# A change to a kernel

A Trainium2 kernel in raw Bass. Each change is traced through the code before it is run; then its result is given, and at the end why.

## The inputs

From the reference program:

~~~python
D_MODEL = 1024
BATCH = 1
SEQ = 256
DEPTH = 2
N_MIXERS = 2
N_DIFF = (DEPTH + 1) // 2
N_RET = DEPTH // 2
DA_HEADS = 8
DA_HEAD_DIM = 64
DA_V_DIM = 2 * DA_HEAD_DIM
Q_BLOCK = 128
RET_HEADS = 4
RET_DK = 256
RET_DV = 512
RET_CHUNK = 128
N_EXPERTS = 64
TOP_K = 8
N_GROUPS = 8
TOPK_GROUPS = 4
EXPERT_FF = 256
SHARED_FF = 256
ROUTED_SCALE = 2.5
DISPATCH_BLOCK = 128
EPS = 1e-6
kernel_name = "hybrid_diffattn_retnet_moe_adaln"
_drawn_inputs = setup_inputs
def setup_inputs(seed: int = 0) -> dict:
    key = jax.random.key(seed)
    ks = jax.random.split(key, 25)
    D, F, SF, E = D_MODEL, EXPERT_FF, SHARED_FF, N_EXPERTS
    nrm = lambda k, shape, s: jax.random.normal(k, shape, jnp.float32) * s
    gain = lambda k, shape: 1.0 + 0.02 * jax.random.normal(k, shape, jnp.float32)
    ret_in = 2 * RET_HEADS * RET_DK + 2 * RET_HEADS * RET_DV
    return {
        "x": nrm(ks[0], (BATCH, SEQ, D), 1.0),
        "c": nrm(ks[1], (BATCH, D), 1.0),
        "norm_mix": gain(ks[2], (DEPTH, D)),
        "norm_ffn": gain(ks[3], (DEPTH, D)),
        "ada_w": nrm(ks[4], (DEPTH, D, 6 * D), 0.5 * D ** -0.5),
        "ada_b": nrm(ks[5], (DEPTH, 6 * D), 0.02),
        "da_w_in": nrm(ks[6], (N_DIFF, D, 6 * DA_HEADS * DA_HEAD_DIM), D ** -0.5),
        "da_w_out": nrm(ks[7], (N_DIFF, DA_HEADS * DA_V_DIM, D), (DA_HEADS * DA_V_DIM) ** -0.5),
        "da_lq1": nrm(ks[8], (N_DIFF, DA_HEAD_DIM), 0.1),
        "da_lk1": nrm(ks[9], (N_DIFF, DA_HEAD_DIM), 0.1),
        "da_lq2": nrm(ks[10], (N_DIFF, DA_HEAD_DIM), 0.1),
        "da_lk2": nrm(ks[11], (N_DIFF, DA_HEAD_DIM), 0.1),
        "da_subln": gain(ks[12], (N_DIFF, DA_V_DIM)),
        "ret_w_in": nrm(ks[13], (N_RET, D, ret_in), D ** -0.5),
        "ret_w_out": nrm(ks[14], (N_RET, RET_HEADS * RET_DV, D), (RET_HEADS * RET_DV) ** -0.5),
        "ret_gn": gain(ks[15], (N_RET, RET_HEADS * RET_DV)),
        "router_w": nrm(ks[16], (DEPTH, D, E), D ** -0.5),
        "router_b": nrm(ks[17], (DEPTH, E), 0.01),
        "exp_w1": nrm(ks[18], (DEPTH, E, D, F), D ** -0.5),
        "exp_w3": nrm(ks[19], (DEPTH, E, D, F), D ** -0.5),
        "exp_w2": nrm(ks[20], (DEPTH, E, F, D), F ** -0.5),
        "sh_w1": nrm(ks[21], (DEPTH, D, SF), D ** -0.5),
        "sh_w3": nrm(ks[22], (DEPTH, D, SF), D ** -0.5),
        "sh_w2": nrm(ks[23], (DEPTH, SF, D), SF ** -0.5),
        "final_norm": gain(ks[24], (D,)),
    }
def setup_inputs(seed=0):
    import zlib
    import numpy as np
    out = dict(_drawn_inputs(seed))
    spreads = {}
    factors = {'da_lk1': 4.382, 'da_lq2': 4.776, 'ret_gn': 6.727, 'final_norm': 2.847}
    for name, (base, spread) in spreads.items():
        noise = np.random.default_rng([zlib.crc32(name.encode()), seed]).standard_normal(out[name].shape)
        drawn = base * np.exp(spread * noise) if base else spread * noise
        out[name] = __import__('jax').numpy.asarray(drawn.astype(out[name].dtype))
    for name, factor in factors.items():
        out[name] = (out[name] * factor).astype(out[name].dtype)
    return out
~~~

## The kernel

This version passes the check below. Parts that the changes do not touch are left out, as marked.

~~~python
import math
from contextlib import ExitStack
import concourse.bass as bass
from concourse import mybir
F32 = mybir.dt.float32
BF16 = mybir.dt.bfloat16
F32R = mybir.dt.float32r
I32 = mybir.dt.int32
ALU = mybir.AluOpType
ACT = mybir.ActivationFunctionType
AX_X = mybir.AxisListType.X
P = 128
EPS = 1e-6
RING = 12
TW = 2048
SLOTS = 64
DA_HEADS, DA_DH = 8, 64
RET_HEADS, RET_DK = 4, 256
GROUPS, TOPG, TOPK = 8, 4, 8
ROUTED_SCALE = 2.5
FAR = 1e30
FIRST = 65536.0
LATER = [(0, 2), (0, 3), (0, 4), (1, 0), (1, 1), (1, 3), (1, 4), (0, 5), (1, 2), (1, 5)]
BESIDE = {3: 0, 6: 1, 9: 2, 10: 3}
MIX0 = [kind * 4 + part for part in range(4) for kind in range(3)]
def plan_stream():
    later = [[("ada", l, 4 * s + q) for q in range(4)] for l, s in LATER]
    order = [("ada", 0, i) for i in range(8)]
    for i in range(12):
        order.append(("mix_in", 0, i))
        if i in BESIDE:
            order += later[BESIDE[i]]
    order += sum(later[4:7], [])
    order += [("mix_out", 0, i) for i in range(4)] + later[7]
    order += [("shared", 0, i) for i in range(3)] + [("pad",)]
    moe = {0: len(order)}
    order += [("expert", 0, i) for i in range(132)]
    order += later[8] + [("mix_in", 1, i) for i in range(24)] + [("mix_out", 1, i) for i in range(8)] + later[9]
    order += [("shared", 1, i) for i in range(3)] + [("pad",)]
    moe[1] = len(order)
    order += [("expert", 1, i) for i in range(132)]
    return order, moe
def trunk(nc, x, c, norm_mix, norm_ffn, ada_w, ada_b, da_w_in, da_w_out, da_lq1, da_lk1, da_lq2, da_lk2,
          da_subln, ret_w_in, ret_w_out, ret_gn, router_w, router_b, exp_w1, exp_w3, exp_w2,
          sh_w1, sh_w3, sh_w2, final_norm, out):
    _, T, D = x.shape
    TC, KD = T // P, D // P
    E = router_w.shape[2]
    PAIRS = E // 2
    STEPS = PAIRS // 2
    BIG_RANKS = ((0, 2, 0), (2, 5, 8), (5, 6, 4), (6, 10, 14), (10, 11, 6), (11, STEPS, 22))
    NH = D // 512
    LAM_INIT = 0.8 - 0.6 * math.exp(-0.3 * 0)
    DEPTH = 2
    DA_ITEMS = 2 * DA_HEADS
    order, MOE0 = plan_stream()
    where = {key: n for n, key in enumerate(order) if key[0] != "pad"}
    loads = [sum(1 for m in range(n % RING, n + 1, RING) if order[m][0] != "pad") for n in range(len(order))]
    assert all(MOE0[l] % 2 == 0 for l in range(DEPTH))
    with ExitStack() as ctx:
        def sb(name, shape, dt=F32):
            return ctx.enter_context(nc.sbuf_tensor(name, shape, dt))
        def sb2(name, width):
            with nc.sbuf_tensor(name + "_r", [P, width], F32R) as as_f32r:
                pass
            return sb(name, [P, width]), as_f32r
        def sem(name):
            return ctx.enter_context(nc.semaphore(name))
        ring, ring_r = zip(*(sb2(f"ring{i}", 2 * TW) for i in range(RING // 2)))
        X = sb("X", [P, TC, D])
# ... lines 71 to 89 left out
        before = sb("before", [P, GROUPS, GROUPS])
# ... lines 91 to 108 left out
        banks = [ctx.enter_context(nc.psum_tensor(f"bank{i}", [P, 512], F32)) for i in range(8)]
        mod_dram = nc.dram_tensor("mod_dram", [DEPTH, 6, D], F32, kind="Internal").ap()
# ... lines 111 to 118 left out
        raw2_1 = arena[:, 2304:2560]
# ... lines 120 to 144 left out
        def high_of(key):
            kind, l, i = key
            return first_high[i] if (kind, l) == ("mix_in", 1) and i < 3 else high[kind, l][i % 2]
# ... lines 148 to 154 left out
        S = arena_r[:, 5120:5376]
# ... lines 156 to 209 left out
        ada_done, bank_rows_read, rows_ready, row0_ready = (
            sem(n) for n in ("ada_done", "bank_rows_read", "rows_ready", "row0_ready"))
# ... lines 212 to 218 left out
        proj_done, proj_out = sem("proj_done"), sem("proj_out")
# ... lines 220 to 225 left out
        decay_arg, decay_exp, decay_ready = sem("decay_arg"), sem("decay_exp"), sem("decay_ready")
        out_done, first_rows_out, x_new = sem("out_done"), sem("first_rows_out"), sem("x_new")
        part_hi, rest_ready, part_mid, parts_ready = (sem(n) for n in ("part_hi", "rest_ready", "part_mid", "parts_ready"))
        scoresT_ready, weights_ready = sem("scoresT_ready"), sem("weights_ready")
# ... lines 230 to 233 left out
        U = [{n: sem(f"{n}{l}") for n in (
# ... lines 235 to 241 left out
        def tile_src(key):
            kind, l, i = key
            if kind == "ada":
                s, q = i // 4, i % 4
                return ada_w[l].rearrange("(p k) n -> p k n", k=KD)[:, 2 * q:2 * q + 2, s * D:(s + 1) * D]
            if kind == "mix_in":
                w, at = (da_w_in[0], MIX0[i]) if l == 0 else (ret_w_in[0], i)
                return w.rearrange("(p k) n -> p k n", k=KD)[:, :, at * 256:(at + 1) * 256]
            if kind == "mix_out":
                w = (da_w_out if l == 0 else ret_w_out)[0]
                return w[i * 256:(i + 1) * 256, :].rearrange("(b p) n -> p b n", p=P)
            w = (sh_w1, sh_w3, sh_w2)[i][l]
            return w.rearrange("(p k) n -> p k n", k=KD) if i < 2 else w.rearrange("(p b) n -> p b n", b=2)
        def slot(n):
            return ring[n % RING // 2][:, (n % 2) * TW:(n % 2 + 1) * TW]
        def slot_r(n):
            return ring_r[n % RING // 2][:, (n % 2) * TW:(n % 2 + 1) * TW]
        def tile_in(n):
            return slot(n).rearrange("p (k n) -> p k n", k=KD)
        def tile_out(n):
            return slot(n).rearrange("p (b n) -> p b n", b=2)
        def arrived(eng, n):
            eng.wait_ge(landed[n % RING], 16 * loads[n])
        turns = [("proj", i) for i in range(3)]
        for i in range(3, 12):
            turns.append(("proj", i))
            if i in BESIDE:
                turns.append(("ada", BESIDE[i]))
        turns += [("ada", k) for k in range(4, 7)]
        proj0_bank = {i: banks[7 * (n % 2)] for n, (kind, i) in enumerate(turns) if kind == "proj"}
        proj1_bank = {i: banks[3 + ((i + 1) % 4 if i < 16 else (i + 1) % 2)] for i in range(24)}
        ada_bank = {k: banks[7 * (n % 2)] for n, (kind, k) in enumerate(turns) if kind == "ada"}
        ada_bank.update({7: banks[4], 8: banks[3], 9: banks[4]})
        split = [("mix_in", 0, i) for i in range(12)] + [("mix_out", 0, i) for i in range(4)] + [("shared", 0, i) for i in range(2)]
        split += [("mix_in", 1, i) for i in range(24)] + [("mix_out", 1, i) for i in range(8)] + [("shared", 1, i) for i in range(2)]
        def parts_of(key):
            hi, lo = high_of(key), slot_r(where[key])
            if key[0] == "mix_out":
                return [a.rearrange("p (b n) -> p b n", b=2) for a in (hi, lo)]
            return [a.rearrange("p (k n) -> p k n", k=KD) for a in (hi, lo)]
        oT_bank = [banks[i] for i in (1, 2, 3, 0)]
        def early(t):
            return t.rearrange("p (c h) -> p c h", c=TC)[:, :, 0:DA_HEADS - 2]
        def last_heads(t):
            return t.rearrange("p (c h) -> p c h", c=TC)[:, :, DA_HEADS - 2:DA_HEADS]
        yT_bank = [banks[(1, 2, 7)[n % 3]] for n in range(2 * RET_HEADS)]
        block = ctx.enter_context(nc.Block())
        @block.sync
        def _(sp):
            def load(n, src):
                out_rows = order[n][0] in ("mix_out", "ada") or order[n][0:3:2] == ("shared", 2)
                sp.dma_start(tile_out(n) if out_rows else tile_in(n), src).then_inc(landed[n % RING], 16)
            def load_expert(l, buf, t, pair):
                w = (exp_w1, exp_w3, exp_w1, exp_w3, exp_w2, exp_w2)[t][l][bass.ds(pair[(0, 0, 1, 1, 0, 1)[t]], 1), :, :]
                place, done = (slot(MOE0[l] + 6 * buf + t), landed[(MOE0[l] + 6 * buf + t) % RING]) if buf < 2 else (third[t], third_in[t])
                if t < 4:
                    sp.dma_start(place.rearrange("p (k n) -> p k n", k=KD), w.rearrange("o (p k) n -> p (o k) n", k=KD)
                                 ).then_inc(done, 16)
                else:
                    sp.dma_start(place.rearrange("p (b n) -> p b n", b=2), w.rearrange("o (p b) n -> p (o b) n", b=2)
                                 ).then_inc(done, 16)
            def chosen_pair(first):
                return [sp.value_load(expert_at[0:1, bass.ds(first + j, 1)], min_val=0, max_val=E - 1) for j in range(2)]
            units = [sp.alloc_register(f"sp_units{l}") for l in range(DEPTH)]
            def passes_of(l, q):
                sp.reg_add(units[l], units[l], sp.value_load(npass[0:1, bass.ds(q, 1)], min_val=1, max_val=8))
            def pair_used(l, t, q):
                if t == 0:
                    passes_of(l, q)
                if t in (0, 4):
                    sp.wait_ge(U[l]["up_done" if t == 0 else "down1"], sp.snap(units[l], min_val=1, max_val=255))
            at = 0
            for l in range(DEPTH):
                for n in range(at, MOE0[l] + RING):
                    m = n - RING
                    if m >= 0 and order[m][0] == "expert":
                        pair_used(l - 1, (n - at) % 6, PAIRS - 2 + (n - at) // 6)
                    if order[n][0] == "pad":
                        continue
                    if m >= 0 and order[m][0] != "expert":
                        sp.wait_ge(tiles_used, sum(order[i][0] != "expert" for i in range(m + 1)))
                    if n < MOE0[l]:
                        load(n, tile_src(order[n]))
                    else:
                        t = n - MOE0[l]
# ... lines 327 to 352 left out
        def _(pool):
            steps = [0]
            def step(ins):
                ins.then_inc(pool_step, 1)
                steps[0] += 1
                pool.wait_ge(pool_step, steps[0])
# ... lines 359 to 405 left out
            def store_rows(l, first, count, ready):
                pool.wait_ge(rows_ready, ready)
                rows = (browA if (l, first) == (0, 2) else row5 if (l, first) == (0, 5) else row2_1 if (l, first) == (1, 2)
                        else row5_1 if (l, first) == (1, 5) else browB[:, first:first + count, :])
                for q in range(4):
                    pool.dma_start(mod_dram[l, first:first + count].rearrange("s (q n) -> q s n", q=4)[q:q + 1],
                                   rows[32 * q:32 * q + 1, :, :]).then_inc(rows_stored, 16)
            def spread(l, s, done):
                pool.dma_start(gains[:, s, :], mod_dram[l, s:s + 1, :].broadcast_to([P, D])).then_inc(done, 16)
            def turn_mods(l, first):
                pool.dma_start(mod_T[:, l, first:first + 2, :],
                               mod_dram[l, first:first + 2].rearrange("s (p k) -> p s k", k=KD)
                               ).then_inc(mod_T_in[2 * l + first // 3], 16)
# ... lines 419 to 455 left out
            for l in range(DEPTH):
# ... lines 457 to 466 left out
                if l == 1:
                    pool.wait_ge(x_new, 6)
                    pool.dma_start(gains[:, 4, :], final_norm.rearrange("(a d) -> a d", a=1).broadcast_to([P, D])
                                   ).then_inc(last_gain, 16)
# ... lines 471 to 503 left out
                if l == 0:
                    pool.wait_ge(routed_done, 2)
                    for q in range(4):
                        pool.dma_start(row2_1[32 * q:32 * q + 1, 0, :], ada_b[1:2, 2 * D + 256 * q:2 * D + 256 * (q + 1)]
                                       ).then_inc(row2_1_in, 16)
                    pool.wait_ge(bank_rows_read, 9)
                    pool.wait_ge(row2_1_in, 16 * 4)
                    nc.gpsimd.tensor_tensor(row2_1[:, 0, :], raw2_1, row2_1[:, 0, :], ALU.add).then_inc(rows_ready, 1)
                    store_rows(1, 2, 1, 9)
                    pool.wait_ge(x_new, 4)
                    for q in range(4):
                        pool.dma_start(row5_1[32 * q:32 * q + 1, 0, :], ada_b[1:2, 5 * D + 256 * q:5 * D + 256 * (q + 1)]
# ... lines 516 to 519 left out
        def _(act):
# ... lines 521 to 523 left out
            nc.scalar.activation(cs[:, :], cT[:, :], ACT.Silu).then_inc(c_silu, 1)
            def release(k):
                act.sem_inc(tiles_used, k)
            norms = [0]
            def load_root_table():
                nc.scalar.activation(lexp[:, 0:1], ident[:, 0:1], ACT.Sqrt)
            def norm_stats():
                n = norms[0]
                if n in (2, 4):
                    load_root_table()
                for tc in range(TC):
                    if n == 0:
                        act.wait_ge(x_in, 16)
                    else:
                        act.wait_ge(x_new, TC * (n - 1) + tc + 1)
                    nc.scalar.activation(h[:, tc, :], X[:, tc, :], ACT.Square, accum_out=ss[:, tc:tc + 1]
                                         ).then_inc(sumsq, 1)
                    if n == 0:
                        act.wait_ge(eps_set, 1)
                    act.wait_ge(sumsq, TC * n + tc + 1)
                    nc.scalar.activation(rs[:, tc:tc + 1], ss[:, tc:tc + 1], ACT.Sqrt, scale=1.0 / D, bias=eps[:, 0:1]).then_inc(root, 1)
                    if n == 2 and tc == 0:
                        act.wait_ge(ada_done, 2 + 8 + 1)
                        nc.scalar.copy(raw2_1, ada_bank[8][:, 0:256]).then_inc(bank_rows_read, 1)
                        release(4)
                norms[0] += 1
            def evict_hT():
                n = norms[0] - 1
                by_act, by_dve = ((0, 2, 3), (1,)) if n == 0 else ((0, 2), (1, 3))
                def evict(m):
                    act.wait_ge(h_turned, 4 * n + m + 1)
                    for kk in range(2):
                        k = 2 * m + kk
                        ins = nc.scalar.activation(hT_full[:, k, :], banks[m][:, T * kk:T * kk + T], ACT.Identity,
                                                   scale=mod_T[:, n // 2, 3 * (n % 2) + 1, k:k + 1],
                                                   bias=mod_T[:, n // 2, 3 * (n % 2), k:k + 1])
                    ins.then_inc(hT_act, 1)
                def round_high(m):
                    if m in by_act:
                        act.wait_ge(hT_act, (2 * n + 1 if n else 0) + by_act.index(m) + 1)
                    else:
                        act.wait_ge(hT_dve, (2 * n - 1 if n else 0) + by_dve.index(m) + 1)
                    nc.scalar.copy(hT_hi[:, 2 * m:2 * m + 2, :], hT_full[:, 2 * m:2 * m + 2, :]).then_inc(hT_rounded, 1)
                act.wait_ge(mod_T_in[n], 1 if n == 0 else 16)
                evict(0)
                round_high(0)
                evict(2)
                round_high(1)
                if n == 0:
                    evict(3)
                round_high(2)
                round_high(3)
            def round_w(*key):
                if key in split:
                    arrived(act, where[key])
                    nc.scalar.copy(high_of(key), slot(where[key])).then_inc(w_hi, 1)
            norm_stats()
            for hd in range(RET_HEADS):
# ... lines 582 to 584 left out
            for s in range(2):
                act.wait_ge(ada_done, s + 1)
                release(4)
            proj = [0]
            def evict_proj(dst, func=None):
                act.wait_ge(proj_done, proj[0] + 1)
                bank = proj0_bank[proj[0]] if proj[0] < 12 else proj1_bank[proj[0] - 12]
                src = bank[:, :].rearrange("p (m t) -> p m t", m=2)
                if func is None:
                    nc.scalar.copy(dst, src).then_inc(proj_out, 1)
                else:
                    nc.scalar.activation(dst, src, func).then_inc(proj_out, 1)
                proj[0] += 1
                release(1)
            def mixer_out(l, i):
                act.wait_ge(out_done, (0 if l == 0 else 4) + i + 1)
                release(1)
                round_w("mix_out", l, i + 2)
            def round_rw(l):
                act.wait_ge(late_consts_in, 16 * 5)
                act.wait_ge(rows_stored, 192)
                nc.scalar.copy(rw_hi, rw[:, :, :]).then_inc(rw_rounded, 1)
            def moe(l):
                norm_stats()
                round_w("shared", l, 1)
                nc.scalar.activation(lexp[:, 0:1], ident[:, 0:1], ACT.Sigmoid)
                release_ada(7 if l == 0 else 9)
                evict_hT()
                def part_high(tc):
                    nc.scalar.copy(parts[:, tc, 0, :], h[:, tc, :]).then_inc(part_hi, 1)
                part_high(0)
                act.wait_ge(logits_done, l + 1)
                nc.scalar.activation(scoreT, banks[0][:, 0:T], ACT.Sigmoid).then_inc(scoresT_ready, 1)
                part_high(1)
                nc.scalar.activation(lexp[:, 0:1], ident[:, 0:1], ACT.Silu)
                act.wait_ge(sh_up, l + 1)
                nc.scalar.activation(sg, banks[0][:, :], ACT.Silu).then_inc(sh_silu, 1)
                release(2)
                for tc in range(TC):
                    act.wait_ge(rest_ready, TC * l + tc + 1)
                    nc.scalar.copy(parts[:, tc, 1, :], h[:, tc, :]).then_inc(part_mid, 1)
                act.wait_ge(sh_down, l + 1)
                release(MOE0[l] - where["shared", l, 2])
                act.wait_ge(route_ready, l + 1)
                u = U[l]
                unit = act.alloc_register(f"act_unit{l}")
                act.reg_mov(unit, 0)
                with act.Fori(0, STEPS) as it:
                    for kind in range(2):
                        n = act.value_load(npass[0:1, bass.ds(it * 2 + kind, 1)], min_val=1, max_val=(4, 8)[kind])
                        F = (256, P)[kind]
                        with act.Fori(0, n):
                            g = act.snap(unit, min_val=0, max_val=254)
                            act.wait_ge(u["gathered"], g * 2 + 1)
                            for k in range(4):
                                to, got = xg[:, k, :], banks[2][:, P * k:P * k + P]
                                if kind == 1:
                                    to = to.rearrange("p (b n) -> p b n", b=2)
                                    got = banks[2][:, P * k:P * k + SLOTS].unsqueeze(1).to_broadcast([P, 2, SLOTS])
                                ins = nc.scalar.activation(to, got, ACT.Identity,
                                                           scale=mod_T[:, l, 4, k:k + 1], bias=mod_T[:, l, 3, k:k + 1])
                                if k % 2:
                                    ins.then_inc(u["xg_lo"], 1)
                            act.wait_ge(u["up_done"], g + 1)
                            nc.scalar.activation(sg[:, 0:F], banks[1][:, 0:F], ACT.Silu).then_inc(u["silu_done"], 1)
                            act.wait_ge(u["eh_turned"], g + 1)
                            nc.scalar.copy(ehT[:, 0:F // P, :], banks[2][:, 0:F].rearrange("p (b n) -> p b n", n=P)
                                           ).then_inc(u["ehT_ready"], 1)
                            for hf in range(NH):
                                act.wait_ge(u[f"down{hf}"], g + 1)
                                nc.scalar.copy(y[:, 0, 512 * hf:512 * hf + 512], banks[hf][:, :]).then_inc(u["y_hi"], 1)
                            act.reg_add(unit, unit, 1)
            def evict_aT(n):
                act.wait_ge(a_turned, n + 1)
                W = P * (1 + n % 2)
                nc.scalar.copy(da_aT[:, n % 2, 0:1 + n % 2, :], banks[5 + n % 2][:, 0:W].rearrange("p (b q) -> p b q", q=P)
                               ).then_inc(aT_ready, 1)
            def square_o(n):
                act.wait_ge(o_ready, n + 1)
                if n >= 2:
                    act.wait_ge(o_sumsq, n - 1)
                nc.scalar.activation(da_junk[:, n % 2, :], da_o[:, n % 2, n // 2, :], ACT.Square,
                                     accum_out=ss[:, DA_HEADS * (n % 2) + n // 2:DA_HEADS * (n % 2) + n // 2 + 1]
                                     ).then_inc(o_sumsq, 1)
# ... lines 669 to 673 left out
            def evict_proj0(i):
                part = i // 3
                evict_proj((qT[:, 2 * part:2 * part + 2, :], kT[:, 2 * part:2 * part + 2, :],
                            da_v[:, :, 256 * part:256 * (part + 1)])[i % 3])
                if i + 2 < 12:
                    round_w("mix_in", 0, i + 2)
            def exps(n):
                W = P * (1 + n % 2)
                act.wait_ge(s_ready, n + 1)
                for m in range(2):
                    nc.scalar.activation(da_s[:, n % 2, m, 0:W], da_s[:, n % 2, m, 0:W], ACT.Exp, scale=0.125,
                                         bias=soft[:, 0, n, m:m + 1], accum_out=soft[:, 1, n, m:m + 1]).then_inc(exp_done, 1)
            def release_ada(k):
                act.wait_ge(ada_done, 2 + k + 1)
                release(4)
            evict_proj0(0)
# ... lines 690 to 718 left out
            def evict_oT(m):
                act.wait_ge(o_turned, m + 1)
                nc.scalar.activation(oT_full_at[0][:, 512 * m:512 * m + 512], oT_bank[m][:, :], ACT.Copy, scale=subs[:, 0:1]
                                     ).then_inc(oT_full, 1)
            def round_oT(m):
                act.wait_ge(oT_full, m + 1)
                nc.scalar.copy(da_oT[:, 512 * m:512 * m + 512], oT_full_at[0][:, 512 * m:512 * m + 512]).then_inc(oT_hi, 1)
            evict_aT(13)
            exps(15)
# ... lines 728 to 733 left out
            square_o(13)
            round_w("mix_out", 0, 0)
            evict_aT(15)
            evict_oT(0)
# ... lines 738 to 742 left out
            square_o(15)
            round_w("mix_out", 0, 1)
            evict_oT(2)
            round_oT(2)
            act.wait_ge(o_meansq, 2)
            nc.scalar.activation(last_heads(rs), last_heads(ss), ACT.Sqrt).then_inc(o_root, 1)
            mixer_out(0, 0)
            evict_oT(3)
            round_oT(3)
            mixer_out(0, 1)
            round_rw(0)
            mixer_out(0, 2)
            round_w("shared", 0, 0)
            mixer_out(0, 3)
            moe(0)
            round_w("mix_in", 1, 0)
            norm_stats()
            evict_hT()
            round_w("mix_in", 1, 1)
            def evict_proj1(i):
                if i < 4:
                    evict_proj(qT[:, 2 * i:2 * i + 2, :])
                elif i < 8:
                    if i == 4:
                        act.wait_ge(rows_stored, 320)
                    evict_proj(kT[:, 2 * (i - 4):2 * (i - 4) + 2, :])
                elif i < 16:
                    evict_proj(ret_v[:, :, 256 * (i - 8):256 * (i - 7)])
                else:
                    evict_proj(ret_sg[:, 2 * (i - 16):2 * (i - 16) + 2, :], ACT.Silu)
                round_w("mix_in", 1, i + 2)
            def keep_head(hd):
                for qb in range(TC):
                    n = 2 * hd + qb
                    act.wait_ge(pv_done, DA_ITEMS + n + 1)
                    if n >= 1:
                        act.wait_ge(o_sumsq, DA_ITEMS + n)
                    nc.scalar.activation(ret_junk, banks[5 + qb][:, :], ACT.Square, accum_out=ss[:, n:n + 1]).then_inc(o_sumsq, 1)
                    nc.scalar.copy(ret_o[:, qb, hd, :], banks[5 + qb][:, :]).then_inc(o_ready, 1)
            def round_yT(hd):
                act.wait_ge(oT_full, 4 + 4 * (hd + 1))
                nc.scalar.copy(ret_yT[:, :, hd, :], oT_full_at[1][:, 1024 * hd:1024 * hd + 1024].rearrange("p (c d) -> p c d", c=2)
                               ).then_inc(oT_hi, 1)
            for i in range(16):
# ... lines 787 to 802 left out
            evict_proj1(22)
            round_w("mix_out", 1, 0)
            evict_proj1(23)
            round_w("mix_out", 1, 1)
            for i in range(2):
                mixer_out(1, i)
            round_yT(3)
            for i in range(2, 7):
                mixer_out(1, i)
                if i == 5:
                    round_rw(1)
            load_root_table()
            round_w("shared", 1, 0)
            mixer_out(1, 7)
            moe(1)
            norm_stats()
            for tc in range(TC):
                act.wait_ge(h_ready, 2 * 4 + tc + 1)
                act.dma_start(out[0, P * tc:P * (tc + 1), :], h[:, tc, :]).then_inc(written, 16)
            act.wait_ge(written, 16 * TC)
        @block.tensor
        def _(pe):
            def ada(l, s, bank):
                tiles = [where["ada", l, 4 * s + q] for q in range(4)]
                for k in range(KD):
                    if k % 2 == 0:
                        arrived(pe, tiles[k // 2])
                    for q in range(4):
                        ins = nc.tensor.matmul(bank[32 * q:32 * q + 32, :],
                                               cb[:, k, :], tile_out(tiles[k // 2])[:, k % 2, 256 * q:256 * q + 256],
                                               start=(k == 0), stop=(k == KD - 1))
                ins.then_inc(ada_done, 1)
            norms = [0]
            def turn_h():
                for tc in range(TC):
                    pe.wait_ge(h_ready, TC * norms[0] + tc + 1)
                    for m in range(4):
                        for kk in range(2):
                            ins = nc.tensor.transpose(
                                banks[m][:, T * kk + P * tc:T * kk + P * tc + P],
                                h[:, tc, P * (2 * m + kk):P * (2 * m + kk + 1)], ident[:, :])
                        if tc == TC - 1:
                            ins.then_inc(h_turned, 1)
                norms[0] += 1
            def hT_there(k):
                if k % 2 == 0:
                    pe.wait_ge(hT_split, 4 * (norms[0] - 1) + k // 2 + 1)
            def product(out, a, b, first, last):
                for i, (x1, x2) in enumerate(((0, 0), (0, 1), (1, 0))):
                    ins = nc.tensor.matmul(out, a[x1], b[x2], start=(first and i == 0), stop=(last and i == 2),
                                           skip_group_check=True)
                return ins
            def w_there(*key):
                pe.wait_ge(w_lo, split.index(key) + 1)
            hTs = (hT_hi, hT_lo)
            proj = [0]
            def project_half(l, i, m, bank, token_major):
                ws = parts_of(("mix_in", l, i))
                for k in range(KD):
                    if i == 0 and m == 0:
                        hT_there(k)
                    if token_major:
                        a, b = [x[:, k, P * m:P * m + P] for x in hTs], [w[:, k, :] for w in ws]
                    else:
                        a, b = [w[:, k, P * m:P * m + P] for w in ws], [x[:, k, :] for x in hTs]
                    ins = product(bank[:, 256 * m:256 * m + 256], a, b, k == 0, k == KD - 1)
                return ins
            def project(l, i, token_major):
                w_there("mix_in", l, i)
                if proj[0] >= 16:
                    pe.wait_ge(proj_out, proj[0] - 3)
                bank = proj1_bank[i]
                project_half(l, i, 0, bank, token_major)
                project_half(l, i, 1, bank, token_major).then_inc(proj_done, 1)
                proj[0] += 1
            def mix_out(l, i, tiles, src):
                w_there("mix_out", l, i)
                ws = parts_of(("mix_out", l, i))
                pe.wait_ge(oT_split, (i + 1 if l == 0 else 4 + i // 2 + 1))
                if i < tiles - 1:
# ... lines 883 to 885 left out
                for b, tc in blocks:
                    for hf in range(NH):
                        ins = product(banks[4 + NH * tc + hf][:, :], src(2 * i + b, tc),
                                      [w[:, b, 512 * hf:512 * hf + 512] for w in ws], i == 0 and b == 0,
                                      i == tiles - 1 and b == 1)
                    if i == tiles - 1 and b == 1 and tc == 0:
                        ins.then_inc(first_rows_out, 1)
                ins.then_inc(out_done, 1)
            def da_oT_of(ch, tc):
                return [x[:, T * ch + P * tc:T * ch + P * tc + P] for x in (da_oT, oT_lo[0])]
            def ret_yT_of(ch, tc):
                at = T * (ch % 2) + P * tc
                return [ret_yT[:, ch // 2 % 2, ch // 4, at:at + P], oT_lo[1][:, T * ch + P * tc:T * ch + P * tc + P]]
            def moe(l):
                k = (7, 9)[l]
                pe.wait_ge(x_new, 4 * l + 1)
                ada(*LATER[k], ada_bank[k][:, 0:256])
                turn_h()
# ... lines 904 to 951 left out
                def combine(tc, last=False):
                    for hf in range(NH):
                        for r in range(2):
                            ins = nc.tensor.matmul(banks[4 + NH * tc + hf][:, :], S[:, P * tc:P * tc + P],
                                                   y[:, r, 512 * hf:512 * hf + 512], start=False, stop=(last and r == 1),
                                                   skip_group_check=True)
                    return ins
# ... lines 959 to 962 left out
                def step_of(it, nth):
                    for kind in range(2):
# ... lines 965 to 974 left out
                        W = P // len(lanes)
                        def arrived_now(t):
                            if p % 3 < 2:
                                pe.wait_ge(landed[(t0 + t) % RING], it * 32 + 16 * loads[t0 + t])
                            else:
                                pe.wait_ge(third_in[t], it * 32 + 16 * (10 * l + p // 3 + 1))
# ... lines 981 to 1065 left out
            def bank_read(n):
                if n >= 0:
                    kind, i = turns[n]
                    pe.wait_ge(proj_out if kind == "proj" else bank_rows_read, i + 1)
            def later(k):
                bank_read(turns.index(("ada", k)) - 2)
                ada(*LATER[k], ada_bank[k][:, 0:256])
            def first_half(i):
                w_there("mix_in", 0, i)
                bank_read(turns.index(("proj", i)) - 2)
                project_half(0, i, 0, proj0_bank[i], i % 3 == 2)
            def second_half(i):
                project_half(0, i, 1, proj0_bank[i], i % 3 == 2).then_inc(proj_done, 1)
                proj[0] += 1
            def scores(n):
                hd, qb = n // 2, n % 2
                pe.wait_ge(proj_out, 3 * (n // 4) + 2)
                if n >= 2:
                    pe.wait_ge(s_ready, n - 1)
                for m in range(2):
                    ins = nc.tensor.matmul(banks[1 + 2 * (n % 2) + m][:, 0:P * (1 + qb)],
                                           qT[64 * m:64 * m + 64, hd, P * qb:P * qb + P],
                                           kT[64 * m:64 * m + 64, hd, 0:P * (1 + qb)], start=True, stop=True)
                ins.then_inc(scored, 1)
            def turn_a(n):
                pe.wait_ge(a_ready, n + 1)
                if n >= 2:
                    pe.wait_ge(o_ready, n - 1)
                for kb in range(1 + n % 2):
                    ins = nc.tensor.transpose(banks[5 + n % 2][:, P * kb:P * kb + P], da_a[:, n % 2, P * kb:P * kb + P], ident[:, :])
                ins.then_inc(a_turned, 1)
            def attend(n):
                hd, qb = n // 2, n % 2
                pe.wait_ge(aT_ready, n + 1)
                pe.wait_ge(proj_out, 3 * (n // 4) + 3)
                for kb in range(1 + qb):
                    ins = nc.tensor.matmul(banks[5 + n % 2][:, T:T + P], da_aT[:, n % 2, kb, :], da_v[:, kb, P * hd:P * hd + P],
                                           start=(kb == 0), stop=(kb == qb))
                ins.then_inc(pv_done, 1)
# ... lines 1105 to 1111 left out
            for part in range(3):
# ... lines 1113 to 1119 left out
                scores(n + 3)
                later(part)
                first_half(i + 1)
                attend(n + 1)
                second_half(i + 1)
                turn_a(n + 2)
                if part == 2:
                    later(3)
                first_half(i + 2)
                attend(n + 2)
# ... lines 1130 to 1135 left out
            scores(14)
            later(4)
            attend(12)
            turn_a(13)
            scores(15)
            later(5)
            attend(13)
            turn_a(14)
            later(6)
            attend(14)
            def turn_o(m):
                for hh in range(2):
                    for tc in range(TC):
                        ins = nc.tensor.transpose(oT_bank[m][:, T * hh + P * tc:T * hh + P * tc + P], da_o[:, tc, 2 * m + hh, :],
                                                  ident[:, :])
                ins.then_inc(o_turned, 1)
            pe.wait_ge(s_ready, DA_ITEMS)
            pe.wait_ge(o_normed, 1)
            turn_o(0)
            turn_a(15)
            turn_o(1)
            turn_o(2)
            attend(15)
            pe.wait_ge(o_ready, DA_ITEMS)
            pe.wait_ge(bank_rows_read, 7)
            for i in range(4):
                mix_out(0, i, 4, da_oT_of)
                if i == 0:
                    pe.wait_ge(o_normed, 2)
                    turn_o(3)
            moe(0)
            ada(*LATER[8], ada_bank[8][:, 0:256])
            pe.wait_ge(bank_rows_read, 9)
            turn_h()
            for i in range(16):
                project(1, i, token_major=(i >= 8))
            def gate_half(j, m):
                i = 16 + j
                if m == 0:
                    w_there("mix_in", 1, i)
                    pe.wait_ge(proj_out, 12 + i - 1)
                project_half(1, i, m, proj1_bank[i], False)
            def gate_tile(j):
                gate_half(j, 0)
                gate_end(j)
            def gate_end(j):
                project_half(1, 16 + j, 1, proj1_bank[16 + j], False).then_inc(proj_done, 1)
                proj[0] += 1
            def ret_scores(hd):
                if hd >= 1:
                    pe.wait_ge(s_ready, DA_ITEMS + hd)
                for kk in range(2):
                    nc.tensor.matmul(banks[0][:, 0:T], kT[:, 2 * hd + kk, 0:P], qT[:, 2 * hd + kk, :], start=(kk == 0), stop=(kk == 1))
                for kk in range(2):
                    ins = nc.tensor.matmul(banks[0][:, T:T + P], kT[:, 2 * hd + kk, P:T], qT[:, 2 * hd + kk, P:T],
                                           start=(kk == 0), stop=(kk == 1))
                ins.then_inc(scored, 1)
            def ret_attend(hd):
                pe.wait_ge(s_ready, DA_ITEMS + hd + 1)
                v = [ret_v[:, jb, 512 * hd:512 * hd + 512] for jb in range(2)]
                if hd == 0:
                    pe.wait_ge(proj_out, 28)
                else:
                    pe.wait_ge(o_ready, DA_ITEMS + 2 * hd)
                nc.tensor.matmul(banks[5][:, :], ret_s[:, 0:P], v[0], start=True, stop=True).then_inc(pv_done, 1)
                nc.tensor.matmul(banks[6][:, :], ret_s[:, P:T], v[0], start=True, stop=False)
                nc.tensor.matmul(banks[6][:, :], ret_s[:, T:T + P], v[1], start=False, stop=True).then_inc(pv_done, 1)
            def ret_turn(hd):
                for half in range(2):
                    n = 2 * hd + half
                    if n >= 3:
                        pe.wait_ge(oT_full, 4 + 2 * (n - 3) + 2)
                    for j in range(2):
                        d = P * (2 * half + j)
                        for tc in range(TC):
                            ins = nc.tensor.transpose(yT_bank[n][:, T * j + P * tc:T * j + P * tc + P],
                                                      ret_o[:, tc, hd, d:d + P], ident[:, :])
                    ins.then_inc(o_turned, 1)
# ... lines 1214 to 1248 left out
        def _(dve):
            steps = [0]
            def step(ins):
                ins.then_inc(dve_step, 1)
                steps[0] += 1
                dve.wait_ge(dve_step, steps[0])
# ... lines 1255 to 1271 left out
            def low_part(*key):
                dve.wait_ge(w_hi, split.index(key) + 1)
                nc.vector.tensor_tensor(slot_r(where[key]), slot(where[key]),
                                        high_of(key), ALU.subtract).then_inc(w_lo, 1)
            def evict_hT():
                n = norms[0] - 1
                def evict(m):
                    dve.wait_ge(h_turned, 4 * n + m + 1)
                    for kk in range(2):
                        k = 2 * m + kk
                        ins = nc.vector.tensor_scalar(hT_full[:, k, :], banks[m][:, T * kk:T * kk + T],
                                                      mod_T[:, n // 2, 3 * (n % 2) + 1, k:k + 1],
                                                      mod_T[:, n // 2, 3 * (n % 2), k:k + 1], ALU.mult, ALU.add)
                    ins.then_inc(hT_dve, 1)
                def low(m):
                    dve.wait_ge(hT_rounded, 4 * n + m + 1)
                    nc.vector.tensor_tensor(hT_lo[:, 2 * m:2 * m + 2, :], hT_full[:, 2 * m:2 * m + 2, :],
                                            hT_hi[:, 2 * m:2 * m + 2, :], ALU.subtract).then_inc(hT_split, 1)
                dve.wait_ge(mod_T_in[n], 1 if n == 0 else 16)
                evict(1)
                if n == 0:
                    low_part("mix_in", 0, 0)
                low(0)
                if n > 0:
                    evict(3)
                for m in range(1, 4):
                    low(m)
            def update_x(gate, done):
                for tc in range(TC):
                    dve.wait_ge(*done[tc])
                    for hf in range(NH):
                        ins = nc.vector.tensor_tensor(h[:, tc, 512 * hf:512 * hf + 512], banks[4 + NH * tc + hf][:, :],
                                                      gains[:, gate, 512 * hf:512 * hf + 512], ALU.mult)
                    step(ins)
                    ins = nc.vector.tensor_tensor(X[:, tc, :], X[:, tc, :], h[:, tc, :], ALU.add).then_inc(x_new, 1)
            def split_rw(l):
                dve.wait_ge(rw_rounded, l + 1)
                nc.vector.tensor_tensor(rw_lo, rw[:, :, :], rw_hi, ALU.subtract).then_inc(rw_split, 1)
            def moe(l):
# ... lines 1311 to 1314 left out
                def rest_part(tc):
                    dve.wait_ge(part_hi, TC * l + tc + 1)
                    nc.vector.tensor_tensor(h[:, tc, :], h[:, tc, :], parts[:, tc, 0, :], ALU.subtract).then_inc(rest_ready, 1)
                def low_rest_part(tc):
                    dve.wait_ge(part_mid, TC * l + tc + 1)
                    return nc.vector.tensor_tensor(parts[:, tc, 2, :], h[:, tc, :], parts[:, tc, 1, :], ALU.subtract)
# ... lines 1321 to 1400 left out
                with dve.Fori(0, STEPS) as it:
                    for kind in range(2):
                        n = dve.value_load(npass[0:1, bass.ds(it * 2 + kind, 1)], min_val=1, max_val=(4, 8)[kind])
                        F, W = (256, P)[kind], (SLOTS, SLOTS // 2)[kind]
                        with dve.Fori(0, n):
# ... lines 1406 to 1435 left out
                            for hf in range(NH):
                                dve.wait_ge(u["y_hi"], g * 2 + hf + 1)
                                nc.vector.tensor_tensor(y[:, 1, 512 * hf:512 * hf + 512], banks[hf][:, :],
                                                        y[:, 0, 512 * hf:512 * hf + 512], ALU.subtract
                                                        ).then_inc(u[f"bank{hf}_read"], 1)
                            dve.reg_add(unit, unit, 1)
                dve.wait_ge(gates_in, (32, 48)[l])
                update_x(5, ((routed_done, 2 * l + 1), (routed_done, 2 * l + 2)))
            norm_root()
            dve.wait_ge(rows0_in, 16 * 8)
            dve.wait_ge(ada_done, 2)
            step(nc.vector.tensor_tensor(mrow0[:, 1, :], banks[4][:, 256:512], brow0[:, 1, :], ALU.add))
            nc.vector.scalar_tensor_tensor(out=mrow0[:, 1, :], in0=mrow0[:, 1, :], scalar=1.0, in1=nrow0[:, 0, :],
# ... lines 1449 to 1454 left out
            def later_rows(k):
# ... lines 1456 to 1464 left out
                else:
                    row = browA[:, sec - 2, :] if l == 0 else browB[:, sec, :]
                dve.wait_ge(ada_done, 2 + k + 1)
                nc.vector.tensor_tensor(row, ada_bank[k][:, 0:256], row, ALU.add).then_inc(bank_rows_read, 1)
                dve.wait_ge(bank_rows_read, k + 1)
                if sec % 3 == 1:
                    gain = nrowA[:, 0, :] if l == 0 else nrowB[:, sec // 3, :]
# ... lines 1472 to 1483 left out
            def finish_a(n):
                W = P * (1 + n % 2)
                dve.wait_ge(exp_done, 2 * n + 2)
                step(nc.vector.reciprocal(soft[:, 2, n, :], soft[:, 1, n, :]))
                step(nc.vector.tensor_tensor(soft[:, 2, n, 1:2], soft[:, 2, n, 1:2], nlam[:, :], ALU.mult))
                if n >= 2:
                    dve.wait_ge(a_turned, n - 1)
                step(nc.vector.tensor_scalar(da_a[:, n % 2, 0:W], da_s[:, n % 2, 0, 0:W], soft[:, 2, n, 0:1], None, ALU.mult))
                nc.vector.scalar_tensor_tensor(out=da_a[:, n % 2, 0:W], in0=da_s[:, n % 2, 1, 0:W], scalar=soft[:, 2, n, 1:2],
                                               in1=da_a[:, n % 2, 0:W], op0=ALU.mult, op1=ALU.add).then_inc(a_ready, 1)
            def keep_o(n):
                dve.wait_ge(pv_done, n + 1)
                nc.vector.tensor_copy(da_o[:, n % 2, n // 2, :], banks[5 + n % 2][:, T:T + P]).then_inc(o_ready, 1)
            def mask_scores(n):
                hd, qb = n // 2, n % 2
                W = P * (1 + qb)
# ... lines 1500 to 1540 left out
            def mean_squares(some, items):
                dve.wait_ge(o_sumsq, items)
                nc.vector.tensor_scalar(some(ss), some(ss), 1.0 / P, EPS, ALU.mult, ALU.add).then_inc(o_meansq, 1)
            def normalize_o(some, heads, nth):
                dve.wait_ge(o_root, nth)
                step(nc.vector.reciprocal(some(rs), some(rs)))
                for tc in range(TC):
                    o = da_o[:, tc, heads, :]
                    ins = nc.vector.tensor_tensor(o, o, some(rs)[:, tc, :].unsqueeze(2).to_broadcast([P, o.shape[1], P]), ALU.mult)
                ins.then_inc(o_normed, 1)
            def low_oT(m):
                dve.wait_ge(oT_hi, m + 1)
                nc.vector.tensor_tensor(oT_lo[0][:, 512 * m:512 * m + 512], oT_full_at[0][:, 512 * m:512 * m + 512],
                                        da_oT[:, 512 * m:512 * m + 512], ALU.subtract).then_inc(oT_split, 1)
# ... lines 1555 to 1583 left out
            def mask_ret(hd):
                dve.wait_ge(scored, DA_ITEMS + hd + 1)
                if hd >= 1:
                    dve.wait_ge(pv_done, DA_ITEMS + 2 * hd)
                nc.vector.scalar_tensor_tensor(out=ret_s[:, 0:T], in0=banks[0][:, 0:T], scalar=RET_DK ** -0.5,
                                               in1=decay[:, hd, :], op0=ALU.mult, op1=ALU.mult)
                nc.vector.scalar_tensor_tensor(out=ret_s[:, T:T + P], in0=banks[0][:, T:T + P], scalar=RET_DK ** -0.5,
                                               in1=decay[:, hd, 0:P], op0=ALU.mult, op1=ALU.mult).then_inc(s_ready, 1)
            def gated_yT(hd):
                dve.wait_ge(proj_out, 28 + 2 * hd + 2)
                for ch in range(4 * hd, 4 * hd + 4):
                    dve.wait_ge(o_turned, 4 + ch // 2 + 1)
                    nc.vector.scalar_tensor_tensor(out=oT_full_at[1][:, T * ch:T * ch + T],
                                                   in0=yT_bank[ch // 2][:, T * (ch % 2):T * (ch % 2) + T],
                                                   scalar=gn[:, ch:ch + 1], in1=ret_sg[:, ch, :], op0=ALU.mult, op1=ALU.mult
                                                   ).then_inc(oT_full, 1)
            def low_yT(hd):
                dve.wait_ge(oT_hi, 4 + hd + 1)
                full, low = [x[1][:, 1024 * hd:1024 * hd + 1024].rearrange("p (c d) -> p c d", c=2) for x in (oT_full_at, oT_lo)]
                nc.vector.tensor_tensor(low, full, ret_yT[:, :, hd, :], ALU.subtract).then_inc(oT_split, 1)
# ... lines 1604 to 1644 left out
_INS = ["x", "c", "norm_mix", "norm_ffn", "ada_w", "ada_b", "da_w_in", "da_w_out", "da_lq1", "da_lk1", "da_lq2",
        "da_lk2", "da_subln", "ret_w_in", "ret_w_out", "ret_gn", "router_w", "router_b", "exp_w1", "exp_w3",
        "exp_w2", "sh_w1", "sh_w3", "sh_w2", "final_norm"]
_OUTS = [((1, 256, 1024), "float32")]
def kernel(**inputs):
# ... lines 1650 to 1655 left out
    for name in _INS:
        a = _np.ascontiguousarray(inputs[name])
        arrays[f"in_{name}_dram"] = a
        args.append(nc.dram_tensor(f"in_{name}_dram", a.shape, _mybir.dt.from_np(a.dtype), kind="ExternalInput").ap())
    for i, (shape, dtype) in enumerate(_OUTS):
        dt = _mybir.dt.from_np(_np.dtype(dtype))
        args.append(nc.dram_tensor(f"out_{i}_dram", shape, dt, kind="ExternalOutput").ap())
# ... lines 1663 to 1667 left out
~~~

## The check

Each version is built for the chip and then run in the instruction-level simulator with its race detector on. The run must end, and the outputs must be finite and agree with the reference within bounds. A version can fail by a data race, a semaphore race, a deadlock, NaN or inf, wrong values, a read of memory that it has not written, or a refusal by the build. The simulator fills memory that was never written with NaN and refuses most reads of bytes that still belong to an earlier tile.

## Change 1, to the kernel above

~~~diff
--- before.py
+++ after.py
@@ -35,7 +35,7 @@
     order += [("shared", 0, i) for i in range(3)] + [("pad",)]
     moe = {0: len(order)}
     order += [("expert", 0, i) for i in range(132)]
-    order += later[8] + [("mix_in", 1, i) for i in range(24)] + [("mix_out", 1, i) for i in range(8)] + later[9]
+    order += [("mix_in", 1, 0)] + later[8] + [("mix_in", 1, i) for i in range(1, 24)] + [("mix_out", 1, i) for i in range(8)] + later[9]
     order += [("shared", 1, i) for i in range(3)] + [("pad",)]
     moe[1] = len(order)
     order += [("expert", 1, i) for i in range(132)]
@@ -269,9 +269,9 @@
                 turns.append(("ada", BESIDE[i]))
         turns += [("ada", k) for k in range(4, 7)]
         proj0_bank = {i: banks[7 * (n % 2)] for n, (kind, i) in enumerate(turns) if kind == "proj"}
-        proj1_bank = {i: banks[3 + ((i + 1) % 4 if i < 16 else (i + 1) % 2)] for i in range(24)}
+        proj1_bank = {i: banks[3 + ((i + 2) % 4 if i < 16 else i % 2)] for i in range(24)}
         ada_bank = {k: banks[7 * (n % 2)] for n, (kind, k) in enumerate(turns) if kind == "ada"}
-        ada_bank.update({7: banks[4], 8: banks[3], 9: banks[4]})
+        ada_bank.update({7: banks[4], 8: banks[4], 9: banks[4]})
         split = [("mix_in", 0, i) for i in range(12)] + [("mix_out", 0, i) for i in range(4)] + [("shared", 0, i) for i in range(2)]
         split += [("mix_in", 1, i) for i in range(24)] + [("mix_out", 1, i) for i in range(8)] + [("shared", 1, i) for i in range(2)]
         def parts_of(key):
@@ -542,10 +542,6 @@
                         act.wait_ge(eps_set, 1)
                     act.wait_ge(sumsq, TC * n + tc + 1)
                     nc.scalar.activation(rs[:, tc:tc + 1], ss[:, tc:tc + 1], ACT.Sqrt, scale=1.0 / D, bias=eps[:, 0:1]).then_inc(root, 1)
-                    if n == 2 and tc == 0:
-                        act.wait_ge(ada_done, 2 + 8 + 1)
-                        nc.scalar.copy(raw2_1, ada_bank[8][:, 0:256]).then_inc(bank_rows_read, 1)
-                        release(4)
                 norms[0] += 1
             def evict_hT():
                 n = norms[0] - 1
@@ -759,9 +755,13 @@
             norm_stats()
             evict_hT()
             round_w("mix_in", 1, 1)
+            act.wait_ge(ada_done, 2 + 8 + 1)
+            nc.scalar.copy(raw2_1, ada_bank[8][:, 0:256]).then_inc(bank_rows_read, 1)
             def evict_proj1(i):
                 if i < 4:
                     evict_proj(qT[:, 2 * i:2 * i + 2, :])
+                    if i == 0:
+                        release(4)
                 elif i < 8:
                     if i == 4:
                         act.wait_ge(rows_stored, 320)
@@ -822,16 +822,17 @@
             act.wait_ge(written, 16 * TC)
         @block.tensor
         def _(pe):
-            def ada(l, s, bank):
+            def ada(l, s, bank, ks=range(KD)):
                 tiles = [where["ada", l, 4 * s + q] for q in range(4)]
-                for k in range(KD):
+                for k in ks:
                     if k % 2 == 0:
                         arrived(pe, tiles[k // 2])
                     for q in range(4):
                         ins = nc.tensor.matmul(bank[32 * q:32 * q + 32, :],
                                                cb[:, k, :], tile_out(tiles[k // 2])[:, k % 2, 256 * q:256 * q + 256],
                                                start=(k == 0), stop=(k == KD - 1))
-                ins.then_inc(ada_done, 1)
+                if k == KD - 1:
+                    ins.then_inc(ada_done, 1)
             norms = [0]
             def turn_h():
                 for tc in range(TC):
@@ -1164,10 +1165,13 @@
                     pe.wait_ge(o_normed, 2)
                     turn_o(3)
             moe(0)
-            ada(*LATER[8], ada_bank[8][:, 0:256])
-            pe.wait_ge(bank_rows_read, 9)
+            pe.wait_ge(x_new, 3)
+            ada(*LATER[8], ada_bank[8][:, 0:256], range(KD // 2))
             turn_h()
+            ada(*LATER[8], ada_bank[8][:, 0:256], range(KD // 2, KD))
             for i in range(16):
+                if i == 3:
+                    pe.wait_ge(bank_rows_read, 9)
                 project(1, i, token_major=(i >= 8))
             def gate_half(j, m):
                 i = 16 + j
~~~

### Trace

1. The diff, in order.
- `plan_stream`: `("mix_in", 1, 0)` moves ahead of the four `later[8]` tiles. Ring slots and `landed` are touched.
- `proj1_bank`: `(i + 2) % 4` below 16, `i % 2` from 16 on. Banks 3 to 6 are touched.
- `ada_bank[8]`: bank 3 becomes bank 4.
- ScalarE `norm_stats`: the wait on `ada_done`, the copy to `raw2_1` and `release(4)` go.
- ScalarE after `round_w("mix_in", 1, 1)`: the wait and copy return, with `release(4)` inside `evict_proj1(0)`.
- TensorE `ada`: takes `ks`, and increments `ada_done` only when `k == KD - 1`.
- TensorE after `moe(0)`: a wait on `x_new` 3, half of ada 8, `turn_h`, the other half, and the wait on `bank_rows_read` 9 moved before `project(1, 3)`.

2. Stream. The section has the same tile count, so `MOE0[1]` and its parity stay. Relative positions are now 0 for mix_in 0, 1 to 4 for ada, and 5 to 11 for mix_in 1 to 7. `pair_used` goes by position and not kind, so positions 0 to 3 still wait on `up_done` and position 4 on `down1`. `loads` counts positions, with no pad moved. `load` picks the view from `order[n][0]`, so shapes follow. The load side closes.

3. Does `tiles_used` still release in stream order? Position 12 needs position 0 released: `evict_proj(0)` does `release(1)` after `proj_done`. Position 13 needs one more: `release(4)` follows, and ScalarE has already waited `ada_done` 11. The count after `evict_proj1(0)` is five more, covering positions 0 to 4. Then each `evict_proj` adds one. A middle trip, position 16, reuses position 4 and needs exactly those five. No early release appears.

4. Can the stream hang? ScalarE needs `h_turned` before its new wait. TensorE waits `x_new` 3, then needs ada tiles 0 and 1 at positions 1 and 2, then turns h. DVE's `x_new` needs `routed_done`, which comes from the MoE and not from ada 8. ScalarE statistics no longer wait for ada. The second half needs positions 3 and 4, loaded after `down1`. `bank_rows_read` 9 needs `ada_done` 11, already issued before `project(1, 0)`. No cycle is printed.

5. Does the split ada keep its sum? First half k=0..3 has `start` only at k=0; second half k=4..7 has `start=False` and increments at k=7. Bank 4 is written in four quadrants at columns 0:256. Between the halves `turn_h` writes banks 0 to 3 only. The Trainium skill's PSUM page says `first_mm` clears written bits of its own bank and quadrants, so bank 4 keeps its bits. The sum is preserved.

6. Is bank 4 free at the first half? The combine leaves banks 4 and 5 for tc 0 and banks 6 and 7 for tc 1. `update_x` does `step(ins)` on the h product before X's addition increments `x_new`. The mixer gives 1 and 2, the MoE gives 3 and 4, so 3 means banks 4 and 5 were read. DVE may still read 6 and 7, which are other banks. Closed by `pe.wait_ge(x_new, 3)`.

7. First projections. i=0 goes to bank 5 (free at `x_new` 3); i=1 to bank 6, free because h for tc 1 had to exist before `turn_h` ended. i=2 goes to bank 3, which DVE `evict(3)` reads; `project(1, 0)` waits at k=6 for `hT_split` 12, whose `low(3)` follows that eviction. i=3 goes to bank 4, guarded by `bank_rows_read` 9. i=4 has `proj[0]`=16 and waits `proj_out` 13, so bank 5 was evicted.

8. `raw2_1` is `arena[:, 2304:2560]`. Its write is later than before; GpSimd waits `bank_rows_read` 9 before reading. The kT evictions still wait `rows_stored` 320 at i=4, after the copy in ScalarE order. `bank_rows_read` gets its eighth increment from DVE for k=7 and its ninth here, and DVE's k=9 needs `ada_done` 12. No confusion of increments is found.

9. Middle banks: i=12 to 5, 13 to 6, 14 to 3, 15 to 4, 16 to 3, 17 to 4. `gate_half` for i=16 waits `proj_out` 27, so i=14 has left bank 3. i=17 waits 28, so i=15 has left bank 4. `ret_attend(0)` waits 28 before banks 5 and 6. These hold.

10. Last banks: i=22 gives 3, i=23 gives 4. Before the change i=22 had bank 4 and i=23 bank 3. Next user: `mix_out(1, 0)` writes `banks[4 + NH * tc + hf]`, which begins with bank 4 for tc 0, hf 0. Is i=23's eviction ordered before it?

11. Printed waits of `mix_out(1, 0)`: `w_there("mix_out", 1, 0)` and `oT_split` at 5. The first follows DVE's `low_part`, which waits `w_hi` from `round_w("mix_out", 1, 0)`. ScalarE's order is `evict_proj1(22)`, `round_w("mix_out", 1, 0)`, `evict_proj1(23)`. So this wait proves `proj_out` 35 and not 36. In the old layout that covered bank 4. Now bank 4 holds i=23, whose read comes after the round. `oT_split` 5 is `low_yT(0)`, behind `gated_yT(0)` with `proj_out` 30, again short of 36.

12. Other paths. `gate_half` for i=23 waits 34. `ret_turn(3)` waits `oT_full` 12 and 14, both within head 2, where `gated_yT(2)` needed `proj_out` 34. `gated_yT(3)` waits 36, but its `low_yT(3)` is demanded only by `mix_out(1, 6)`. `keep_head(3)` is at or before the left-out ScalarE lines that precede `evict_proj1(22)`, so an `o_ready` wait does not reach eviction 23. `mixer_out` waits on the output and gives TensorE no guard at i=0.

13. The left-out TensorE lines 1214 to 1248 and DVE lines 1604 to 1644 could hold a wait to 36, or could put `gated_yT(3)` before `low_part("mix_out", 1, 0)`. Neither is visible, and the old layout did not need one. The PSUM page says two engines on the same bank and quadrant at once collide, and ScalarE's Silu read of bank 4 beside a TensorE write is that case. It also says `first_mm` overwrites, so values could be lost.

14. Weighing. The stream, releases, split accumulation and first bank cycle close. The new tail parity leaves `evict_proj1(23)` reading bank 4 with no printed order before `mix_out(1, 0)` writes it. The forecast is an unordered PSUM access, with the left-out tail as the main doubt.

Verdict before the run: it fails with a data race (chance of passing: 42 in 100).

### Result

The version failed with a data race.

~~~text
PsumBankConflict: PSUM bank conflict (core 0): Activation READ(bank4) and the earlier PE WRITE(bank4) both use PSUM bank 4, partitions 0-31, and nothing orders them: the earlier instruction is PE instruction #5676 and engine Activation is only synchronized with PE instructions through #5661.
Prior Instruction I-6507 :  PE Matmult out=[dt.float32@bank4_set:[[512, 128], [1, 512]]] in=[dt.float32r@HH_r_set+1024:[[4096, 128], [1, 512]], dt.float32r@arena_r_set+4352:[[12288, 128], [1, 128]]] start_tensor_calc=False stop_tensor_calc=False tile_size=(128, 128) tile_position=(0, 0) 
Current Instruction I-2264 : ACT Activation wait:S[proj_done]>=36 out=[dt.float32@arena_set+11776:[[12288, 128], [1, 512]]] in=[dt.float32@bank4_set:[[512, 128], [1, 512]], 0, 1, 0] func=ActivationFunctionType.Silu  update:S[proj_out]++1
~~~

## Trying a fix

Steps 10 and 11 found this fault. ScalarE's Silu behind `proj_done` 36 is `evict_proj1(23)` reading bank 4, and PE #5676 writes that bank after #5661. `mix_out(1, 0)` must wait for `proj_out` 36; restoring the old parity would put i=16 on i=15's bank.

~~~diff
--- before.py
+++ after.py
@@ -881,4 +881,6 @@
                 ws = parts_of(("mix_out", l, i))
                 pe.wait_ge(oT_split, (i + 1 if l == 0 else 4 + i // 2 + 1))
+                if l == 1 and i == 0:
+                    pe.wait_ge(proj_out, 36)
                 if i < tiles - 1:
                     blocks = [(b, tc) for b in range(2) for tc in range(TC)]
~~~

The 12 evictions of layer 0 and 24 of layer 1 make `proj_out` 36, so bank 4 is read before its first output write. The wait needs only `proj_done` 36, which the message places before #5676, and `round_w("mix_out", 1, 0)`, already demanded by `w_there`. No cycle follows from these. The remaining risk is a later fault, in `moe(1)` or the final values, that the stop hid; passing is much the likelier outcome. Chance of passing: 90 in 100.

The patched version passed the check.

The run confirms that the wait for 36 orders bank 4 and causes no deadlock; the patched version was not run on a chip. The patch cures the fault and keeps all of change 1, giving up the overlap of `mix_out(1, 0)` with the last eviction. "must wait for `proj_out` 36" names one way too firmly: issuing `evict_proj1(23)` before `round_w("mix_out", 1, 0)` would let `w_there` prove that eviction (untried, and the left-out TensorE and DVE lines decide whether that order can run).

## Why change 1 failed

The rule is that a wait orders only what its producer follows: a weight-rounding wait proves the evictions that ScalarE issued before that rounding. Before the change i=22 held bank 4, inside that proof, and i=23 held bank 3, which `mix_out` never touches. The PSUM page says such a collision raises an error and corrupts reads, and that `first_mm` overwrites, so a chip is exposed to harm (not run).

The trace in hindsight. Steps 10 and 11 decided it. Three side statements are false. Step 4, "positions 3 and 4, loaded after `down1`": position 3 follows `up_done`; only position 4 waits for `down1`, as step 2 had it. Step 12, "`oT_full` 12 and 14, both within head 2": with 4 increments from layer 0 and 4 per head, 12 ends head 1; 14 is in head 2. Step 12, "demanded only by `mix_out(1, 6)`": `mix_out(1, 7)` waits for the same `oT_split` 8. None touches the finding. Step 13 left open whether unprinted TensorE or DVE lines supply the missing wait; the message settles that nothing orders this pair, and the patched version passed with that wait added.

To carry over. When a rotation of PSUM banks is shifted, recheck each tile, the last ones too, against the next user of its bank, and count which eviction its wait really proves: here a weight-rounding wait covered the second-last tile but not the last.
